# A change to a kernel

A Trainium2 kernel in Tile. Each change is traced through the code before it is run; then its result is given, and at the end why.

## The inputs

From the reference program:

~~~python
D_MODEL = 1024
BATCH = 1
SEQ = 2048
DEPTH = 1
DEC_BATCH = 1
DEC_SEQ = 64
PAST_LEN = 4096
CHUNK = 64
D_MIX = D_MODEL
D_DELTA = D_MIX // 2
D_POOL = D_MIX - D_DELTA
N_DHEADS = 4
HEAD_DIM = D_DELTA // N_DHEADS
D_QKV = 3 * D_DELTA
CONV_W = 4
POOL_WINDOWS = (2, 4, 8, 16)
N_POOL_GROUPS = len(POOL_WINDOWS)
POOL_GROUP = D_POOL // N_POOL_GROUPS
POOL_HIST = max(POOL_WINDOWS) - 1
D_IN = D_QKV + D_DELTA + 2 * N_DHEADS + D_POOL
D_FF = -(-8 * D_MODEL // (3 * 256)) * 256
EPS = 1e-6
kernel_name = "hybrid_gdn_pool_stream_step"
_drawn_inputs = setup_inputs
def setup_inputs(seed: int = 0) -> dict:
    key = jax.random.key(seed)
    ks = jax.random.split(key, 24)
    nrm = lambda k, shape, s: jax.random.normal(k, shape, jnp.float32) * s
    dt = jnp.exp(jax.random.uniform(ks[8], (DEPTH, N_DHEADS), jnp.float32, np.log(1e-3), np.log(0.1)))
    return {
        "x_prompt": nrm(ks[0], (BATCH, SEQ, D_MODEL), 1.0),
        "x_sample": nrm(ks[1], (DEC_BATCH, DEC_SEQ, D_MODEL), 1.0),
        "state_conv": nrm(ks[2], (DEPTH, DEC_BATCH, CONV_W - 1, D_QKV), 1.0),
        "state_delta": nrm(ks[3], (DEPTH, DEC_BATCH, N_DHEADS, HEAD_DIM, HEAD_DIM), 0.3),
        "state_pool": nrm(ks[4], (DEPTH, DEC_BATCH, POOL_HIST, D_POOL), 1.0),
        "norm1_w": 1.0 + nrm(ks[5], (DEPTH, D_MODEL), 0.05),
        "w_in": nrm(ks[6], (DEPTH, D_MODEL, D_IN), D_MODEL ** -0.5),
        "conv_w": nrm(ks[7], (DEPTH, CONV_W, D_QKV), CONV_W ** -0.5),
        "a_log": jnp.log(jax.random.uniform(ks[9], (DEPTH, N_DHEADS), jnp.float32, 1.0, 16.0)),
        "dt_bias": dt + jnp.log(-jnp.expm1(-dt)),
        "onorm_w": 1.0 + nrm(ks[10], (DEPTH, HEAD_DIM), 0.05),
        "pool_w": nrm(ks[11], (DEPTH, N_POOL_GROUPS, POOL_GROUP, POOL_GROUP), POOL_GROUP ** -0.5),
        "pool_scale": 1.0 + nrm(ks[12], (DEPTH, D_POOL), 0.1),
        "w_out": nrm(ks[13], (DEPTH, D_MIX, D_MODEL), D_MIX ** -0.5),
        "norm2_w": 1.0 + nrm(ks[14], (DEPTH, D_MODEL), 0.05),
        "w_gate": nrm(ks[15], (DEPTH, D_MODEL, D_FF), D_MODEL ** -0.5),
        "w_up": nrm(ks[16], (DEPTH, D_MODEL, D_FF), D_MODEL ** -0.5),
        "w_down": nrm(ks[17], (DEPTH, D_FF, D_MODEL), D_FF ** -0.5),
        "normf_w": 1.0 + nrm(ks[18], (D_MODEL,), 0.05),
    }
def setup_inputs(seed=0):
    import zlib
    import numpy as np
    out = dict(_drawn_inputs(seed))
    spreads = {}
    factors = {'onorm_w': 2.68}
    for name, (base, spread) in spreads.items():
        noise = np.random.default_rng([zlib.crc32(name.encode()), seed]).standard_normal(out[name].shape)
        drawn = base * np.exp(spread * noise) if base else spread * noise
        out[name] = __import__('jax').numpy.asarray(drawn.astype(out[name].dtype))
    for name, factor in factors.items():
        out[name] = (out[name] * factor).astype(out[name].dtype)
    return out
~~~

## The kernel

This version passes the check below. Parts that the changes do not touch are left out, as marked.

~~~python
import collections
import heapq
from contextlib import ExitStack
import concourse.bass as bass
import concourse.tile as tile
from concourse import mybir
from concourse._compat import with_exitstack
F16 = mybir.dt.float16
BF16 = mybir.dt.bfloat16
F32 = mybir.dt.float32
F32R = mybir.dt.float32r
AF = mybir.ActivationFunctionType
ALU = mybir.AluOpType
PSUM = bass.MemoryType.PSUM
DRAM = bass.MemoryType.DRAM
P = 128
D = 1024
KT = D // P
SEQ = 2048
DEC = 64
NTOK = SEQ + DEC
C = 128
# ... lines 23 to 25 left out
WIN = (2, 4, 8, 16)
HP = 15
PB = (512, 512, 512, 512)
NB = tuple(n + (DEC if j == 0 else 0) for j, n in enumerate(PB))
T0 = tuple(sum(NB[:j]) for j in range(len(NB)))
NBLK = len(PB)
MB = max(NB)
# ... lines 33 to 39 left out
PX = PB[0] + 2 * HP + DEC
# ... lines 41 to 52 left out
class Machine:
# ... lines 54 to 58 left out
        self.tiles, self.slots, self.queue, self.parked, self.later, self.early = {}, {}, {}, {}, {}, 0
        self.free = {e: 0.0 for e in ("tensor", "vector", "scalar", "gpsimd", "sync")}
        self.last, self.at, self.calm = None, 0.0, 0
# ... lines 62 to 67 left out
    def span(ap):
# ... lines 69 to 72 left out
        if ap.space == DRAM:
            W = t.shape[-1]
            row, lo = divmod(off, W)
            rows = sum((c - 1) * (st // W) for st, c in pat if st >= W)
            cols = sum((c - 1) * st for st, c in pat if st < W)
            return t.name, row, row + rows + 1, ((lo * size, (lo + cols + 1) * size),)
        W = pat[0][0]
        row, lo = divmod(off, W)
# ... lines 81 to 87 left out
    def note(self, eng, name, args, kw):
        op = Op()
        op.eng, op.call, op.rank, self.n = eng, (name, args, kw), self.n - self.boost, self.n + 1
        op.preds, op.reads, op.succs, op.ready, op.order = {}, set(), [], 0.0, self.n
        op.ldw, op.start, op.tiles = 0.0, None, []
# ... lines 93 to 96 left out
        for x, w in aps:
# ... lines 98 to 105 left out
            for r in wr + rd if w else wr:
                if r[3] is not op and r[0] < p1 and p0 < r[1] and any(a < d and c < b for a, b in r[2] for c, d in runs):
                    op.preds[id(r[3])] = r[3]
                    if not w:
                        op.reads.add(id(r[3]))
            if w:
                gone = lambda r: p0 <= r[0] and r[1] <= p1 and all(any(c <= a and b <= d for c, d in runs) for a, b in r[2])
                wr[:] = [r for r in wr if not gone(r)]
                rd[:] = [r for r in rd if not gone(r)]
# ... lines 115 to 121 stand in the diff
        else:
            self.slots.setdefault(tag, [0.0] * bufs)
        self.queue.setdefault(tag, collections.deque()).append(name)
    def cost(self, op, name, out, ins):
        n = 1
        for d in out.shape[1:]:
# ... lines 128 to 145 left out
        ps = any(x.space == PSUM for x in ins + [out])
# ... lines 147 to 165 left out
    def issue(self):
# ... lines 167 to 172 left out
        def free(op):
            for nm in op.tiles:
                if not self.tiles[nm][1]:
                    self.parked.setdefault(nm, []).append(op)
                    return serve(self.tiles[nm][0])
            heapq.heappush(wait[op.eng], (op.ready, op.order, op))
# ... lines 179 to 185 stand in the diff
                at, self.tiles[nm][1] = heapq.heappop(self.slots[tag]), True
                for op in self.parked.pop(nm):
                    op.ready = max(op.ready, at)
# ... lines 189 to 205 left out
        while len(out) < len(ops):
            best = None
            for e in self.free:
# ... lines 209 to 214 left out
                elif wait[e]:
# ... lines 216 to 306 left out
        late = SLACK if q.eng == "tensor" and p.eng != "sync" and q.order > self.second else 0.0
# ... lines 308 to 310 left out
        self.machine, self.eng = machine, eng
# ... lines 312 to 314 left out
    def __init__(self, machine, pool, early=False, behind=False):
        self.machine, self.pool, self.early, self.behind = machine, pool, early, behind
    def tile(self, shape, dtype, tag, name=None, bufs=1):
        t = self.pool.tile(shape, dtype, tag=tag, name=name, bufs=bufs)
        self.machine.tile(t.tensor.name, (id(self.pool), tag), bufs, self.early, self.behind)
        return t
@with_exitstack
def hybrid_kernel(ctx, tc, a, o):
    nc = machine = Machine(tc.nc)
    act = nc.scalar.activation
    tt = nc.vector.tensor_tensor
    ts = nc.vector.tensor_scalar
    stt = nc.vector.scalar_tensor_tensor
# ... lines 328 to 331 left out
    def mm(out, lhsT, rhs, start, stop, **kw):
        nc.tensor.matmul(out, lhsT, rhs, start=start, stop=stop, **kw)
        n = 1
        for d in out.shape[1:]:
            n *= d
        cost(n, rhs.dtype)
# ... lines 338 to 340 left out
    class Chain:
        def __init__(self, gen, after=0.0, hot=False):
            self.gen, self.at, self.gate, self.done, self.hot = gen, clock["pe"] + after, None, False, hot
            chains.append(self)
        def step(self):
# ... lines 346 to 380 left out
        return Pool(machine, where.enter_context(tc.tile_pool(name=name, bufs=1, **kw)), early, behind)
    cpool, wpool, opool = pool("cpool"), pool("wpool"), pool("opool")
    dpool = ctx.enter_context(tc.tile_pool(name="dpool", bufs=1, space=DRAM))
    psp = pool("psp", space=PSUM)
    banks = []
    bp = pool("bp")
    p1 = ExitStack()
    cp1, gp = pool("cp1", p1, True), pool("gp", p1, True)
    x2d = dpool.tile([KT, P, NTOK], F32, tag="x2d", name="x2d")
    wpd = dpool.tile([KT, P, 512], F32, tag="wpd", name="wpd")
# ... lines 391 to 396 stand in the diff
        if banks:
            banks.append(banks.pop(0))
        tag, n = banks[-1] if banks else ("mm", PSM)
        return psp.tile([P, 512], F32, tag=tag, name=name, bufs=n)
    psg = psmm
    def bank(i, name):
        return psp.tile([P, 512], F32, tag=f"b{i}", name=name, bufs=1)
    x0 = [opool.tile([P, 4, NB[0]], F32, tag="op", name=f"x0_{i}", bufs=2) for i in range(2)]
    S0 = (0, NB[0] // 2), (NB[0] // 2, NB[0] // 2)
    for lo, n in S0:
        for i in range(2):
            nc.sync.dma_start(out=x0[i][:, :, lo : lo + n],
# ... lines 409 to 417 stand in the diff
    nc.vector.memset(onec, 1.0)
    qeps = cpool.tile([P, 1], F32, tag="qeps", name="qeps")
    nc.vector.memset(qeps, P * EPS * EPS)
    nw = cpool.tile([P, 3 * KT], F32, tag="nw", name="nw")
    nc.sync.dma_start(out=nw, in_=a["nw"])
    n1w, n2w, nfw = (nw[:, i * KT : (i + 1) * KT] for i in range(3))
    groups, f0 = [], 0
# ... lines 425 to 435 stand in the diff
        for m in range(KT // 2 * G // 4):
            dindex[f0, m] = len(dindex)
    dscale = cpool.tile([P, 2, len(dindex)], F32, tag="dscale", name="dscale")
    def scale_of(out, squares, n, top, ps, tag="sqb"):
# ... lines 440 to 455 stand in the diff
    def with_pres(j, keys):
        out = []
        for i, key in enumerate(keys):
            out.append(key)
            if i in PRE_AT.get(j, ()) and pres:
# ... lines 461 to 467 stand in the diff
            plan += win[:at] + ([("wout", m) for m in range(KT)] if j else []) + win[at:]
        else:
            plan += win[:1]
            for h in range(NH):
# ... lines 472 to 478 stand in the diff
              for f0, G in groups for m in range(KT // 2 * G // 4)}
    summed = {(groups[gi][0], m) for gi in PRE[0] for m in range(KT // 2)}
# ... lines 481 to 484 left out
    order = []
# ... lines 486 to 498 left out
    ready, due, stored = [], [], set()
# ... lines 500 to 502 left out
    def wtiles(nm, second=False, dt=F32R, pair=False):
        pool, x = (wq["pool"], "2") if second else (wpool, "")
        at = state["at"]
        return (lambda: pool.tile([P, 512], F32, tag="wraw" + x, name=f"wr{nm}_{at}", bufs=6 if second else 4),
                lambda: pool.tile([P, 2, 2, 512] if pair else [P, 2, 512], dt, tag="wsp" + x, name=f"ws{nm}_{at}", bufs=4))
    def wsplit(t, raw, n=512, eng=None):
        nc.scalar.copy(t[:, 0, :n], raw[:, :n])
        (eng or nc.vector).tensor_tensor(out=t[:, 1, :n], in0=raw[:, :n], in1=t[:, 0, :n].bitcast(F32), op=ALU.subtract)
    def prep():
        key = plan[state["at"]]
        state["at"] += 1
        if key[0] == "pre":
# ... lines 515 to 530 stand in the diff
                raw, t = (f() for f in wtiles(f"p{i}"))
# ... lines 532 to 544 stand in the diff
        elif key[0] == "dn":
            _, m, f0, G = key
            raw, parts = (f() for f in wtiles("d", m % 2 == 0))
            nc.sync.dma_start(out=raw[:, : G * P], in_=a["wd"][m][:, f0 * P : (f0 + G) * P])
            wsplit(parts, raw, G * P, nc.vector)
        elif key[0] == "pd":
            key = ("ds", *key[1:])
            prep_down(key, *key[1:])
            return
        elif key[0] == "ds":
            parts = prep_down(key, *key[1:])
        else:
            parts = prep_strassen(key)
# ... lines 558 to 565 left out
    def prep_strassen(key):
# ... lines 567 to 569 left out
        raw, t = {}, {}
# ... lines 571 to 574 left out
        if key in stored:
# ... lines 576 to 578 left out
        sq = cpool.tile([P, 4], F32, tag="sq", name=f"sq{f}", bufs=2)
        junk = junk16()
        for i, (nm, src) in enumerate((("11", "11"), ("S1", "21"), ("22", "22"), ("12", "12"))):
            raw[nm] = wq["pool"].tile([P, 512], F32, tag="graw", name=f"gr{nm}_{f}", bufs=4) if f % 2 else wtiles(nm)[0]()
            nc.sync.dma_start(out=raw[nm], in_=q[src])
            act(junk, raw[nm], AF.Square, accum_out=sq[:, i : i + 1])
        if not wscale:
# ... lines 586 to 592 stand in the diff
            raw[nm] = wtiles(nm, True)[0]()
        gt = nc.gpsimd.tensor_tensor
        gt(out=raw["S3"], in0=raw["11"], in1=raw["S1"], op=ALU.subtract)
        gt(out=raw["S1"], in0=raw["S1"], in1=raw["22"], op=ALU.add)
        gt(out=raw["S2"], in0=raw["S1"], in1=raw["11"], op=ALU.subtract)
        gt(out=raw["S4"], in0=raw["12"], in1=raw["S2"], op=ALU.subtract)
        kept = []
        for i, nm in enumerate(FW):
            if i % 2 == 0:
                kept.append((gsd[i][f], new(i)))
            hi, lo = t[nm][:, 0], t[nm][:, 1]
            act(hi, raw[nm], AF.Copy, scale=s)
# ... lines 605 to 610 stand in the diff
            act(junk, x, AF.Square, accum_out=sq[:, i : i + 1])
        return sq
    def down_scale(f, m, sq):
        i = dindex[f, m]
        scale_of(dscale[:, 0, i : i + 1], sq, 2, 2.0**13, psp.tile([P, 512], F32, tag="mm", name=f"wd{f}_{m}", bufs=PSM))
        nc.vector.reciprocal(dscale[:, 1, i : i + 1], dscale[:, 0, i : i + 1])
        return dscale[:, 0, i : i + 1]
    def split16(hi, lo, x, scale):
        act(hi, x, AF.Copy, scale=scale)
        stt(lo, x, scale, hi, ALU.mult, ALU.subtract)
    def pre_sums(f, m):
# ... lines 622 to 629 left out
        scale = down_scale(f, m, two_squares(f"p{f}_{m}", *whole, stage.bitcast(BF16)[:, :512]))
# ... lines 631 to 635 left out
        for j, (two, parts) in enumerate((((ll, lr), stage), ((tl, tr), pr.bitcast(F16)))):
# ... lines 637 to 640 left out
    def prep_down(key, m, f0, G):
        n, M, t = G // 2 * P, 4 // G, {}
        tiles = [wtiles(f"d{i}", i == 1, F16, True)[1]() for i in range(2)]
# ... lines 644 to 648 left out
        kept = dparts[f0, m]
        if key in stored:
# ... lines 651 to 653 left out
        if (f0, m) in summed:
            i = dindex[f0, m]
            scale = dscale[:, 0, i : i + 1]
# ... lines 657 to 664 left out
        parts = lambda t: t.rearrange("p (m c) -> p m c", m=M)
        left, right = (lambda t: parts(t)[:, :, :n]), (lambda t: parts(t)[:, :, n:])
        top, low = (wtiles(f"d{i}")[0]() for i in "tl")
        for raw, m0 in ((top, m * M), (low, m * M + KT // 2)):
            nc.sync.dma_start(out=parts(raw), in_=a["wd"][m0 : m0 + M, :, f0 * P : (f0 + G) * P].rearrange("m p c -> p m c"))
        scale = down_scale(f0, m, two_squares(f"d{f0}_{m}", top, low, junk16()))
# ... lines 671 to 676 left out
        for part, raw in zip(quad, (top, s31, s24, right(low))):
            if raw.shape != part[:, 0].shape:
                hi, lo = (parts(part[:, q]) for q in range(2))
            else:
                hi, lo = part[:, 0], part[:, 1]
# ... lines 682 to 689 left out
    def weights(*key):
        weights_ahead()
        k, hl = ready.pop(0)
        assert k == key, (k, key)
        return hl
    def dense(ps, w, acts, lo, n, at=lambda k: (k // 4, k % 4), first=True, last=True):
# ... lines 696 to 702 left out
    def product(nm, w, acts):
        ps = psg(nm)[:, :N2]
        for i, t in enumerate(acts):
            ks = slice(i * P, (i + 1) * P)
            for q, (wi, ai) in enumerate(((0, 0), (0, 1), (1, 0))):
                mm(ps, w[:, wi, ks], t[:, ai, :], start=(i == 0 and q == 0), stop=(i == len(acts) - 1 and q == 2))
            pump()
# ... lines 710 to 723 stand in the diff
                if not self.dec:
                    return [(0, 0, self.PB, 0)]
                cut = S0[1][0]
                return [(0, 0, cut, 0), (1, 0, self.PB - cut, cut), (1, self.PB - cut, DEC, sample)]
            self.segs, self.psegs = segs(SO), segs(PSO)
            self.YW = SO + DEC if self.dec else self.PB
            self.PW = HP + (PSO + DEC if self.dec else self.PB)
    def stream_x(src, nm, t0, tag="xs"):
# ... lines 732 to 739 left out
        mm(ps, ones_r, hi, start=True, stop=False)
        mm(ps, ones_r, lo, start=False, stop=True)
    def rstd(tag, r, src, subs, pool, ttag, tbufs, eng, psg=psmm, pace=None):
        for lo, n in subs:
            rs = r[:, lo : lo + n]
            for k in range(KT):
# ... lines 746 to 748 left out
                else:
                    sq = pool.tile([P, n], F32, tag=ttag, name=f"sq{k}{tag}{lo}", bufs=tbufs)
# ... lines 751 to 755 left out
            two = [pool.tile([P, n], F32R, tag=ttag, name=f"{nm}{tag}{lo}", bufs=tbufs)[:, :n] for nm in ("hi", "lo")]
# ... lines 757 to 763 left out
    def norm_stats(B):
# ... lines 765 to 768 left out
        if B.j == 0:
            for _ in rstd("n1_0", B.r, from_x0, S0, gp, "ext", 4, nc.gpsimd, lambda name: bank(0, name)):
                pass
        else:
            Chain(rstd(f"n1_{B.j}", B.r, stream_x(a["xT"], "xa", B.t0), [(0, B.NB)], gp, "ext", 4, nc.gpsimd))
    def room(tiles, n):
        if n == MB:
            return tiles, []
# ... lines 777 to 784 stand in the diff
            sl = slice(lo, lo + n)
            for k in range(KT):
                w, h = n1w[:, k : k + 1], B.h[k][1]
                if B.j == 0:
                    t = from_x0(k, lo, n)
                    act(h[:, 0, sl], t, AF.Copy, scale=w)
# ... lines 791 to 813 stand in the diff
            for m, w, pss in zip(ms, ws, out):
                for (lo, n), ps in zip(B.subs, pss):
                    for k in ks:
                        one_k(B, m, w[k // 4], ps[:, :n], k, slice(lo, lo + n))
                        pump()
        return out if len(ms) > 1 else out[0]
    def one_k(B, m, w, ps, k, sl):
# ... lines 821 to 824 left out
        else:
            cross = (ps, w[:, 1, c], t[:, 1, sl], False, False)
            both = (ps, w[:, 0, c], t[:, 0, sl], k == 0, k == KT - 1)
            for x in (both, cross) if k == 0 else (cross, both):
                mm(*x)
    B = Block(0)
    norm_apply(B)
    for _ in range(PREPS):
        prep()
# ... lines 834 to 840 stand in the diff
        names[nm] = consts[:, at : at + w]
        at += w
    assert at == CW
    ident, convw, onw, psc = names["ident"], names["convw"].rearrange("p (m t) -> p m t", t=4), names["onw"], names["psc"]
    pcnt = names["pcnt"].rearrange("p (g t) -> p g t", t=16)
    poolw = names["poolw"].rearrange("p (g t) -> p g t", t=P)
    sgn, dtb, alog = names["sgn"], names["dtb"][:64], names["alog"][:64]
# ... lines 848 to 884 left out
    class Front:
# ... lines 886 to 902 left out
        def rowmm(self, ps):
            G = self.B.Ghl
# ... lines 905 to 916 left out
            gt = lambda shape, dt, t, bufs, n="": gp.tile(shape, dt, tag=t, name=f"{t.split('_')[0]}{n}_{tag}", bufs=bufs)
# ... lines 918 to 1020 left out
    class Head:
# ... lines 1022 to 1029 left out
        def norm(self, W, po, qsq):
            osq = gp.tile([P, 512], F32, tag="osq", name=f"osq_{self.tag}", bufs=3)
# ... lines 1032 to 1035 left out
            hi = gp.tile([P, 512], F32R, tag="osq", name=f"hi_{self.tag}", bufs=3)
            lo = gp.tile([P, 512], F32R, tag="osq", name=f"lo_{self.tag}", bufs=3)
# ... lines 1038 to 1044 left out
            qsq = gp.tile([P, 512], F32, tag="osq", name=f"qsq_{self.tag}", bufs=3)
# ... lines 1046 to 1051 left out
        def prompt(self):
# ... lines 1053 to 1056 left out
            for f in self.f:
                yield lambda: f.done
                for c in range(2):
# ... lines 1060 to 1072 left out
                    stt(S, S, f.EL[:, c], pk[:, 2 * P : 3 * P], ALU.mult, ALU.add)
                    yield LAT_D
                f.used = True
            osq = yield from self.norm(512, po, qsq)
            if B.kept:
# ... lines 1078 to 1084 stand in the diff
            qsq = self.squares(2 * C)
            half = [(c, i, slice(i * DEC, (i + 1) * DEC), 2 * c + i) for c in range(2) for i in range(2)]
            vnm = gp.tile([P, PX], F32, tag="ext", name=f"vnm_{tag}", bufs=4)[:, :512].rearrange(
# ... lines 1088 to 1114 left out
            osq = yield from self.norm(2 * C, po, qsq)
            split4(self.B.o4, slice(PB[0], MB), osq[:, : 2 * C].rearrange("p (h n) -> p h n", n=DEC))
    def rows(B, pab):
        j, YW, nch = B.j, B.YW, B.nch
        Ghl = B.Ghl = gp.tile([P, SO + P], F32R, tag="Ghl", name=f"Ghl{j}", bufs=2)
        EC = B.EC = gp.tile([P, 4, 16], F32, tag="EC", name=f"EC{j}", bufs=2)
        xr = gp.tile([64, YX], F32, tag="w2", name=f"xr{j}", bufs=2)
# ... lines 1122 to 1131 stand in the diff
        act(er[:, :YW], xr[:, :YW], AF.Abs)
        act(er[:, :YW], er[:, :YW], AF.Exp, scale=-1.0)
        act(er[:, :YW], er[:, :YW], AF.Ln, bias=onec[:64])
        stt(er[:, :YW], xr[:, :YW], 0.0, er[:, :YW], ALU.max, ALU.add)
        Rt = gp.tile([P, SO + P], F32, tag="w2", name=f"Rt{j}", bufs=2)
# ... lines 1137 to 1140 left out
        for lo, n in chunks:
            nc.vector.tensor_tensor_scan(Rt[0:4, lo : lo + n], ones[0:4, :n], Rt[0:4, lo : lo + n], 0.0,
                                         ALU.mult, ALU.add)
        for c, (lo, n) in enumerate(chunks):
# ... lines 1145 to 1150 left out
        for c, (lo, n) in enumerate(chunks):
# ... lines 1152 to 1168 left out
        act(E, Yt, AF.Exp, scale=-1.0)
        act(E, E, AF.Ln, bias=onec)
        act(E, E, AF.Exp, scale=-1.0)
        tt(Yt, Yt, E, ALU.mult)
    def head_project(B, h, first=None):
# ... lines 1174 to 1179 left out
        Yi = [y[:, : B.PB] for y in Ya]
        hs = slice(h * DEC, (h + 1) * DEC)
        Si = [stash[i // 2][:, i % 2, hs] for i in range(4)]
        for i in range(3):
            m = 4 * i + h
            ext = gp.tile([P, PX], F32, tag="ext", name=f"ext{j}_{m}", bufs=4)
# ... lines 1186 to 1192 stand in the diff
            for t in range(1, 4):
                stt(y, ext[:, t : t + B.YW], convw[:, m, t : t + 1], y, ALU.mult, ALU.add)
            if B.dec:
# ... lines 1196 to 1202 stand in the diff
        if B.dec and h == NH - 1:
            for i, Yt in enumerate(stash):
                silu(Yt.rearrange("p i n -> p (i n)"), f"s{i}")
            out.append(Head("s", B, None, *stash))
        return out
    def pool_group(B, g, pp):
        j, PW, win = B.j, B.PW, WIN[g]
# ... lines 1210 to 1216 stand in the diff
            nx = gp.tile([P, PX], F32, tag="pw", name=f"pw{j}_{g}_{step}", bufs=2)
            lo = 2 * step - 1
            nc.gpsimd.tensor_tensor(out=nx[:, lo:PW], in0=cur[:, lo:PW], in1=cur[:, lo - step : PW - step],
                                    op=ALU.add)
            cur, step = nx, 2 * step
        dd = gp.tile([P, PX], F32, tag="pw", name=f"pd{j}_{g}", bufs=2)
        stt(dd[:, HP:PW], cur[:, HP:PW], 1.0 / win, pe[:, HP:PW], ALU.mult, ALU.subtract)
        if j == 0:
            tt(dd[:, HP : HP + 16], cur[:, HP : HP + 16], pcnt[:, g, :], ALU.mult)
            tt(dd[:, HP : HP + 16], dd[:, HP : HP + 16], pe[:, HP : HP + 16], ALU.subtract)
        yield 8.0
        if B.kept:
            nc.sync.dma_start(out=od[4 + g], in_=dd[:, HP:PW])
# ... lines 1230 to 1236 stand in the diff
            for i in range(2):
                t = wpool.tile([P, 512], F32, tag="xs", name=f"fw{g}_{i}", bufs=XBUFS["xs"])
                sl = slice(4 * i, 4 * i + 4)
                t3 = t.rearrange("p (m c) -> p m c", c=P)
                nc.sync.dma_start(out=t3, in_=a["wout"][sl, :, (4 + g) * P : (5 + g) * P].rearrange("m p c -> p m c"))
                yield 4.0
                ps = psg(f"fp{g}_{i}")
                mm(ps, poolw[:, g, :], t, start=True, stop=True)
# ... lines 1245 to 1251 stand in the diff
        for gs in ((0,), (1,), (2,), (3,)) if B.dec else groups:
            pps = project(B, *(17 + g for g in gs))
            for g, pp in zip(gs, pps if len(gs) > 1 else (pps,)):
# ... lines 1255 to 1264 stand in the diff
                for part in (acts[:4], acts[4:]) if len(ms) > 1 else (acts,):
# ... lines 1266 to 1276 stand in the diff
        src = stream_x(a["xT"], "xc", B.t0, "xc")
        ps = {}
        for m, p in LASTO:
            if p:
                ps[m] = bank(m - 3, f"pz{B.j}_{m}") if 3 <= m < 6 else psmm(f"pz{B.j}_{m}")
            w = weights("wl", m, p)
# ... lines 1283 to 1289 stand in the diff
        yield from rstd(f"n2_{b}", r, src, SUBS2, pool, tag, tbufs, nc.gpsimd)
        yield 4.0
        gt = nc.gpsimd.tensor_tensor
# ... lines 1293 to 1327 left out
    for j in range(NBLK):
        first = None
        if j:
# ... lines 1331 to 1336 stand in the diff
        blocks.append(B)
        nxt = Block(j + 1) if j + 1 < NBLK else None
        B.heads, B.pools = [], []
        if prev is None or nxt is None:
            new_o(B)
# ... lines 1342 to 1364 left out
        prev, B = B, (nxt if nxt is not None else B)
    hq = {}
    def load_h(b, names):
        for nm in names:
            for k in range(4):
# ... lines 1370 to 1375 left out
                nc.scalar.copy(t[:, 0], raw)
                (nc.gpsimd if b and k in HPOOL else nc.vector).tensor_tensor(
                    out=t[:, 1], in0=raw, in1=t[:, 0], op=ALU.subtract)
# ... lines 1379 to 1390 stand in the diff
    hA = [bp.tile([P, 12, 2, N2], F16, tag=f"h{i}", name=f"hA{i}") for i in range(2)]
    for i in range(24):
        hq.setdefault(FH[i // 4], []).append(hA[i // 12][:, i % 12])
# ... lines 1394 to 1397 left out
    for nm, t in (("cprompt", hist[:, :, 0]), ("pprompt", phist[:, :, 0]), ("csamp", hist[:, :, 1]), ("psamp", phist[:, :, 1])):
# ... lines 1399 to 1401 left out
    machine.second = len(machine.ops)
# ... lines 1403 to 1414 left out
    def final_norm(b, ys):
        for i in range(2):
            rf = cpool.tile([P, TB2], F32, tag="r", name=f"rf{b}_{i}")
            src = lambda k, *_: ys[k][:, i]
# ... lines 1419 to 1424 left out
        lo = b * TB2 + i * N2
# ... lines 1426 to 1428 left out
        lo, n = ENDS[i]
# ... lines 1430 to 1446 left out
        ps = psg(f"rpnf{b}_{i}")[:, :n]
        mm(ps, ones, rf, start=True, stop=False)
        mm(ps, ones, sq, start=False, stop=True)
        act(rf, ps, AF.Ln, bias=epsc, scale=1.0 / D)
        if i:
            act(ps, rf, AF.Exp, scale=-0.5)
        act(rf, rf, AF.Exp, scale=-0.5)
# ... lines 1454 to 1468 left out
        machine.boost = HURRY
        what(*args)
        machine.boost = 0
# ... lines 1472 to 1476 left out
        raw = f2.tile([P, 2, N2], F32, tag="hr", name=f"hr{tag}", bufs=HRAW)
        if f == groups[gi][0] and not plain(b, gi):
            esq[b, gi] = f2.tile([P, 8], F32, tag="esq", name=f"esq{tag}", bufs=2)
        def add(ps, nw, nh, first=False):
# ... lines 1481 to 1486 left out
        neg, inv = (wscale[0][:, i, f : f + 1] for i in (1, 2))
# ... lines 1488 to 1534 left out
        scale_of(c, esq.pop((b, gi))[:, : 2 * G], 2 * G, 2.0**13, psp.tile([P, 512], F32, tag="mm", name=f"ec{b}_{gi}", bufs=PSM), "sqe")
# ... lines 1536 to 1554 left out
    def down_strassen(b, gi, hs, ys):
        f0, G = groups[gi]
        M = 4 // G
# ... lines 1558 to 1578 left out
    h3, ys, esq, einv = {}, {}, {}, {}
# ... lines 1580 to 1626 left out
PSM = 3
# ... lines 1628 to 1647 left out
STATS0 = 0
ODB = 200
PREPS = 1
# ... lines 1651 to 1658 stand in the diff
HPOOL = (0, 1, 2, 3)
LAT_LOAD = 0.6
CALM = 9
WAIT_STAT = 8.46
CONSTS = (("ident", 128), ("convw", 48), ("onw", 1), ("psc", 4), ("pcnt", 64), ("poolw", 512), ("sgn", 1),
          ("dtb", 1), ("alog", 1), ("sel12", 12), ("sel", 4), ("sconv", 72), ("spool", 120), ("sdelta", 512))
def _layout(inp):
# ... lines 1666 to 1675 left out
    def tiles(w):
        K, M = w.shape
# ... lines 1678 to 1682 left out
    cols = [ab]
# ... lines 1684 to 1687 left out
    r["win"] = tiles(np.concatenate(cols, axis=1))
    r["wout"] = tiles(g["w_out"][0])
# ... lines 1690 to 1730 left out
    for gi, win in enumerate(WIN):
# ... lines 1732 to 1750 left out
    for name, shape in _OUTS.items():
# ... lines 1752 to 1762 left out
~~~

## The check

Each version is built for the chip and then run in the instruction-level simulator with its race detector on. The run must end, and the outputs must be finite and agree with the reference within bounds. A version can fail by a data race, a semaphore race, a deadlock, NaN or inf, wrong values, a read of memory that it has not written, or a refusal by the build. The simulator fills memory that was never written with NaN and refuses most reads of bytes that still belong to an earlier tile. Tile gives a tile its slot at its first write; tiles of one tag take their slots in the order in which the code first writes them, while other ready work may be reordered; a deadlock over slots is found when the kernel is built. The race detector takes semaphore waits and drains, with what follows from them, as order. Queue order serves between TensorE's matmuls and transposes, except in the row-tile case below; on another engine it does not order a compute instruction's write after an earlier compute instruction's read, whatever the distance. It also counts as data races, when nothing orders them, two engines on one PSUM bank and 32-partition quadrant, reads included; two matmuls from different row tiles of one tiling mode into one bank and quadrant; and two Pool instructions in which different Q7 cores both read or both write the same 16 partitions, the cores being counted from each operand's start partition. A wait on an engine's compute instruction covers its earlier compute instructions. Most reads of SBUF or PSUM bytes last written under another tensor's name are refused, padding included.

## Change 1, to the kernel above

~~~diff
--- before.py
+++ after.py
@@ -115,7 +115,7 @@
             (wr if w else rd).append((p0, p1, runs, op))
         self.ops.append(op)
     def tile(self, name, tag, bufs, early, behind):
-        self.tiles[name] = [tag, False, 0, 0.0, early]
+        self.tiles[name] = [tag, False, 0, 0.0, early, self.n]
         if behind:
             self.slots.setdefault(tag, [])
             self.later[tag] = bufs
@@ -179,7 +179,8 @@
         def serve(tag):
             q = self.queue[tag]
             nm = next((nm for nm in (q if tag[1] == "mm" else list(q)[:1]) if nm in self.parked), None)
-            if nm and nm is not q[0] and len(self.slots[tag]) < 2 and self.parked[nm][0].order > self.second:
+            if nm and nm is not q[0] and len(self.slots[tag]) < 2 and (
+                    self.parked[nm][0].order > self.second or self.tiles[nm][5] - self.tiles[q[0]][5] > FAR):
                 return
             if nm and self.slots[tag]:
                 q.remove(nm)
@@ -391,6 +392,8 @@
     od = dpool.tile([KT, P, PB[-2]], F32, tag="od", name="od")
     wsd = {"win": dpool.tile([21, 2, P, 1024], F32, tag="wnd", name="wnd"),
            "wout": dpool.tile([KT, 2, P, 1024], F32, tag="wod", name="wod")}
+    w16 = {"win": dpool.tile([21, P, 2048], F16, tag="wn16", name="wn16"),
+           "wout": dpool.tile([KT, P, 2048], F16, tag="wo16", name="wo16")}
     gsd = {i: dpool.tile([NF, P, 2048 if i < 6 else 1024], F16, tag=f"g{i}", name=f"g{i}") for i in range(0, 7, 2)}
     hpd = dpool.tile([NB2, 7, 4, P, N2], F32, tag="hpd", name="hpd")
     def psmm(name):
@@ -409,9 +412,10 @@
                               in_=a["xT"][4 * i : 4 * i + 4, :, lo : lo + n].rearrange("k p t -> p k t"))
     CW = a["consts"].shape[1]
     consts = cp1.tile([P, CW], F32, tag="consts", name="consts")
-    ones_r = cpool.tile([P, P], F32R, tag="ones", name="ones")
-    ones = ones_r.bitcast(F32)
-    nc.vector.memset(ones, 1.0)
+    one = cpool.tile([P, 1], F32R, tag="ones", name="ones")
+    nc.vector.memset(one.bitcast(F32), 1.0)
+    ones_r = one.to_broadcast([P, P])
+    ones = one.bitcast(F32).to_broadcast([P, P])
     epsc = cpool.tile([P, 1], F32, tag="epsc", name="epsc")
     nc.vector.memset(epsc, EPS)
     onec = cpool.tile([P, 1], F32, tag="onec", name="onec")
@@ -425,11 +429,16 @@
     for G in FGROUPS:
         groups.append((f0, G))
         f0 += G
-    ones_b = cpool.tile([P, P], BF16, tag="onesb", name="onesb")
+    ones_b = cpool.tile([P, 1], BF16, tag="onesb", name="onesb")
     nc.vector.memset(ones_b, 1.0)
     tiny = cpool.tile([P, 1], F32, tag="tiny", name="tiny")
     nc.vector.memset(tiny, TINY)
-    nscale = cpool.tile([P, 1], F32, tag="nscale", name="nscale")
+    nscale = cpool.tile([P, 4], F32, tag="nscale", name="nscale")
+    n1s = cpool.tile([P, KT], F32, tag="n1s", name="n1s")
+    pscale = cpool.tile([P, 2, 21 + KT], F32, tag="pscale", name="pscale")
+    winv, oinv = pscale[:, 1, :21], pscale[:, 1, 21:]
+    oscale = cpool.tile([P, 6], F32, tag="oscale", name="oscale")
+    psq = cpool.tile([P, 2, 21], F32, tag="psq", name="psq")
     wscale = []
     dindex = {}
     for f0, G in groups:
@@ -440,16 +449,28 @@
         cols = (cpool if tag == "sqb" else wq["pool"]).tile([P, 8], BF16, tag=tag, name=f"{tag}{machine.n}", bufs=2)[:, :n]
         nc.vector.tensor_copy(cols, squares[:, :n])
         for i in range(n):
-            mm(ps[:, :1], ones_b, cols[:, i : i + 1], start=i == 0, stop=i == n - 1)
+            mm(ps[:, :1], ones_b.to_broadcast([P, P]), cols[:, i : i + 1], start=i == 0, stop=i == n - 1)
         act(out, ps[:, :1], AF.Ln, bias=tiny, scale=1.0 / top**2)
         act(out, out, AF.Exp, scale=-0.5)
         bits = out.bitcast(mybir.dt.int32)
         nc.vector.tensor_single_scalar(bits, bits, 0x7F800000, ALU.bitwise_and)
-    def weigh_norm():
-        sq = cpool.tile([P, 4], F32, tag="sq", name="sqn", bufs=2)
-        act(dscale[:, 0, :KT], n2w, AF.Square, accum_out=sq[:, :1])
-        scale_of(nscale, sq[:, :1], 1, 2.0**13 / D**0.5, bank(0, "nscale"))
-        ts(n2w, n2w, nscale, None, ALU.mult)
+    def weigh_norms():
+        for i, (w, to, top) in enumerate(((n1w, n1s, 2.0**15), (n2w, n2w, 2.0**13))):
+            sq = cpool.tile([P, 4], F32, tag="sq", name=f"sqn{i}", bufs=2)
+            act(dscale[:, 0, :KT], w, AF.Square, accum_out=sq[:, :1])
+            scale_of(nscale[:, i : i + 1], sq, 1, top / D**0.5, bank(0, f"nscale{i}"))
+            ts(to, w, nscale[:, i : i + 1], None, ALU.mult)
+    def most(out, w, scale, ps):
+        t = psq[:, 0, : w.shape[1]]
+        sq = cpool.tile([P, 4], F32, tag="sq", name=f"sqm{machine.n}", bufs=2)
+        act(t, w, AF.Square, scale=scale)
+        act(t, t, AF.Square)
+        act(t, t, AF.Square, accum_out=sq[:, :1])
+        cols = cpool.tile([P, 8], BF16, tag="sqb", name=f"sqm{machine.n}", bufs=2)[:, :1]
+        nc.vector.tensor_copy(cols, sq[:, :1])
+        mm(ps[:, :1], ones_b.to_broadcast([P, P]), cols, start=True, stop=True)
+        act(out, ps[:, :1], AF.Ln, bias=tiny)
+        act(out, out, AF.Exp, scale=0.25)
     plan, pres = [], []
     for gi, (f0, G) in enumerate(groups):
         pres += [("pre", f0, m) for m in range(KT // 2) if gi in PRE[0]]
@@ -461,7 +482,7 @@
                 out.append(pres.pop(0))
         return out
     for j in range(NBLK):
-        win = [("win", m) for m in range(21)]
+        win = [("hw", "win", m) if j >= J16 else ("win", m) for m in range(21)]
         base = len(plan)
         at = 5 + 4 * OUT_AFTER
         if j < NBLK - 1:
@@ -472,7 +493,7 @@
                 plan += win[1 + 4 * h : 5 + 4 * h] + [win[17 + g] for gs in LASTPOOLS.get(h, ()) for g in gs]
         plan[base:] = with_pres(j, plan[base:])
     assert not pres
-    plan += [("wout", m, 0) for m in range(KT)]
+    plan += [("hw", "wout", m) for m in range(KT)]
     LASTO = ([(m, p) for ms in (range(6), range(6, KT)) for p in (1, 0) for m in ms])
     plan += [("wl", m, p) for m, p in LASTO]
     dparts = {(f0, m): [dpool.tile([P, w], F16, tag=f"dn{i}_{f0}_{m}", name=f"dn{i}_{f0}_{m}") for i, w in enumerate((2048, 1536))]
@@ -515,16 +536,22 @@
             if not state.get("sampled"):
                 return plan.insert(next(i for i in range(state["at"], len(plan)) if plan[i][0] != "pre") + 1, key)
             return pre_sums(*key[1:])
-        if key in stored and key[0] in wsd:
+        if key[0] == "hw":
+            t = wtiles("p", False, F16, True)[1]()
+            if key in stored:
+                nc.sync.dma_start(out=t.rearrange("p i q n -> p (i q n)"), in_=w16[key[1]][key[2]])
+            else:
+                convert(key, t)
+            parts = [t[:, i] for i in range(2)]
+        elif key in stored and key[0] in wsd:
             parts = []
             for i in range(2):
                 t = wtiles(f"p{i}")[1]()
                 nc.sync.dma_start(out=flat(t), in_=wsd[key[0]][key[1], i])
                 parts.append(t)
         elif key[0] == "wl":
-            raw, parts = (f() for f in wtiles("l"))
-            nc.sync.dma_start(out=raw, in_=wpd[key[1]] if key[2] else a["wout"][key[1]][:, :512])
-            wsplit(parts, raw)
+            parts = wtiles("l", False, F16, True)[1]()[:, 0]
+            nc.sync.dma_start(out=parts.rearrange("p q n -> p (q n)"), in_=w16["wout"][key[1]][:, 1024 * key[2] : 1024 * key[2] + 1024])
         elif key[0] in ("win", "wout"):
             parts = []
             for i in range(2):
@@ -532,13 +559,11 @@
                 src = a[key[0]][key[1]][:, 512 * i : 512 * i + 512]
                 nc.sync.dma_start(out=raw, in_=wpd[key[1]] if key[0] == "wout" and i else src)
                 if key == ("win", 0):
-                    r3, h3, l3 = (x.rearrange("p (k c) -> p k c", c=P) for x in (raw, t[:, 0], t[:, 1]))
-                    nc.gpsimd.memset(l3[:, :, 64:].bitcast(F32), 0.0)
-                    nc.scalar.copy(l3[:, :, :64], r3[:, :, :64])
-                    nc.scalar.copy(h3[:, :, :64], r3[:, :, :64])
-                    tt(h3[:, :, 64:], r3[:, :, 64:], l3[:, :, :64].bitcast(F32), ALU.subtract)
+                    columns_ab(raw, t, nc.scalar.copy, lambda lo, x, hi: tt(lo, x, hi.bitcast(F32), ALU.subtract))
                 else:
                     wsplit(t, raw)
+                if key[0] == "win":
+                    act(raw, raw, AF.Square, accum_out=psq[:, i, key[1] : key[1] + 1])
                 parts.append(t)
             if len(key) == 2:
                 due.append((key, [(wsd[key[0]][key[1], i], t) for i, t in enumerate(parts)]))
@@ -586,7 +611,7 @@
             wscale.append(wq["pool"].tile([P, 3, NF], F32, tag="wscale", name="wscale"))
         s, neg, inv = (wscale[0][:, i, f : f + 1] for i in range(3))
         scale_of(s, sq, 4, 2.0**13, psp.tile([P, 512], F32, tag="mm", name=f"ws{f}", bufs=PSM))
-        ts(neg, s, nscale, -1.0, ALU.mult, ALU.mult)
+        ts(neg, s, nscale[:, 1:2], -1.0, ALU.mult, ALU.mult)
         nc.vector.reciprocal(neg, neg)
         ts(inv, neg, -1.0, None, ALU.mult)
         for nm in ("S3", "S2", "S4"):
@@ -605,6 +630,67 @@
             stt(lo, raw[nm], s, hi, ALU.mult, ALU.subtract)
         due.append((key, kept))
         return t
+    def columns_ab(raw, t, high, low):
+        r3, h3, l3 = (x.rearrange("p (k c) -> p k c", c=P) for x in (raw, t[:, 0], t[:, 1]))
+        nc.gpsimd.memset(l3[:, :, 64:].bitcast(F32) if t.dtype == F32R else l3[:, :, 64:], 0.0)
+        high(l3[:, :, :64], r3[:, :, :64])
+        high(h3[:, :, :64], r3[:, :, :64])
+        low(h3[:, :, 64:], r3[:, :, 64:], l3[:, :, :64])
+    def convert(key, t):
+        _, nm, m = key
+        raws = []
+        for i in range(2):
+            raw = wtiles(f"p{i}")[0]()
+            nc.sync.dma_start(out=raw, in_=wpd[m] if nm == "wout" and i else a[nm][m][:, 512 * i : 512 * i + 512])
+            raws.append(raw)
+        if nm == "win":
+            scale = pscale[:, 0, m : m + 1]
+        else:
+            sq = two_squares(f"c{nm}{m}", *raws, t[:, 1, 1].bitcast(BF16))
+            scale, inv = (pscale[:, j, 21 + m : 22 + m] for j in range(2))
+            scale_of(scale, sq, 2, 2.0**15, psp.tile([P, 512], F32, tag="mm", name=f"wc{nm}{m}", bufs=PSM))
+            nc.vector.reciprocal(inv, scale)
+        for i, raw in enumerate(raws):
+            if (nm, m) == ("win", 0):
+                columns_ab(raw, t[:, i], lambda hi, x: act(hi, x, AF.Copy, scale=scale),
+                           lambda lo, x, hi: stt(lo, x, scale, hi, ALU.mult, ALU.subtract))
+            else:
+                split16(t[:, i, 0], t[:, i, 1], raw, scale)
+        due.append((key, [(w16[nm][m], t.rearrange("p i q n -> p (i q n)"))]))
+    def win_scales():
+        cols = gp.tile([P, 2, 21], BF16, tag="cols", name="cols")
+        nc.vector.tensor_copy(cols, psq)
+        ps = psp.tile([P, 512], F32, tag="mm", name="wscales", bufs=PSM)[:, :21]
+        for i in range(2):
+            mm(ps, ones_b.to_broadcast([P, P]), cols[:, i], start=i == 0, stop=i == 1)
+        for i, lo, step in ((0, 4, 4), (1, 17, 1)):
+            act(psq[:, 1, :4], ps[:, lo : lo + 3 * step + 1 : step], AF.Copy, accum_out=oscale[:, i : i + 1])
+        scale = pscale[:, 0, :21]
+        act(scale, ps, AF.Ln, bias=tiny, scale=1.0 / 2.0**30)
+        act(scale, scale, AF.Exp, scale=-0.5)
+        bits = scale.bitcast(mybir.dt.int32)
+        nc.vector.tensor_single_scalar(bits, bits, 0x7F800000, ALU.bitwise_and)
+        ts(winv, scale, nscale[:, :1], None, ALU.mult)
+        nc.vector.reciprocal(winv, winv)
+    def out_scale():
+        zs, pl, n1, on, c, inv = (oscale[:, i : i + 1] for i in range(6))
+        scale_on = nscale[:, 2:3]
+        sq = cpool.tile([P, 4], F32, tag="sq", name="sqon", bufs=2)
+        act(sq[:, 1:2], onw, AF.Square, accum_out=sq[:, :1])
+        ps = psp.tile([P, 512], F32, tag="mm", name="oscale", bufs=PSM)
+        scale_of(scale_on, sq, 1, 1.0, ps)
+        for out, w, scale in ((n1, n1w, nscale[:, :1]), (on, onw, scale_on)):
+            most(out, w, scale, ps)
+            nc.vector.reciprocal(nscale[:, 3:], scale)
+            ts(out, out, nscale[:, 3:], nscale[:, 3:], ALU.mult, ALU.mult)
+        ts(on, on, zs, float(P), ALU.mult, ALU.mult)
+        stt(on, pl, 4.0, on, ALU.mult, ALU.add)
+        tt(on, on, n1, ALU.mult)
+        act(c, on, AF.Ln, bias=tiny, scale=D / 2.0**30)
+        act(c, c, AF.Exp, scale=-0.5)
+        bits = c.bitcast(mybir.dt.int32)
+        nc.vector.tensor_single_scalar(bits, bits, 0x7F800000, ALU.bitwise_and)
+        nc.vector.reciprocal(inv, c)
     def two_squares(name, top, low, junk):
         sq = cpool.tile([P, 4], F32, tag="sq", name=f"sq{name}", bufs=2)
         for i, x in enumerate((top, low)):
@@ -710,14 +796,14 @@
         return ps
     def split(dst, sl, src):
         nc.scalar.copy(dst[:, 0, sl], src)
-        tt(dst[:, 1, sl], src, dst[:, 0, sl].bitcast(F32), ALU.subtract)
+        tt(dst[:, 1, sl], src, dst[:, 0, sl].bitcast(F32) if dst.dtype == F32R else dst[:, 0, sl], ALU.subtract)
     class Block:
         def __init__(self, j):
             self.j, self.t0, self.NB, self.PB = j, T0[j], NB[j], PB[j]
             self.dec = j == 0
             self.o = None
             self.spare = self.o_spare = []
-            self.kept = j == NBLK - 2
+            self.kept, self.last, self.f16 = j == NBLK - 2, j == NBLK - 1, j >= J16
             self.nch = self.PB // C
             self.subs = S0 if self.dec else ((0, self.NB),)
             def segs(sample):
@@ -777,8 +863,13 @@
         flat = [t.rearrange("p k q n -> p (k q n)") for t in tiles]
         return [t[:, : 8 * n].rearrange("p (k q n) -> p k q n", k=4, q=2) for t in flat], [t[:, 8 * n : 8 * n + 512] for t in flat]
     def norm_apply(B):
-        hh, B.spare = room([bp.tile([P, 4, 2, MB], F32R, tag=f"h{i}", name=f"h{i}_{B.j}") for i in range(2)], B.NB)
-        B.h = [(k, hh[k // 4][:, k % 4]) for k in range(KT)]
+        if B.f16:
+            t = bp.tile([P, 9216], F16, tag=f"h{(B.j + 1) % 2}", name=f"h_{B.j}")
+            hh = t[:, : 16 * B.NB].rearrange("p (k q n) -> p k q n", k=KT, q=2)
+            B.h = [(k, hh[:, k]) for k in range(KT)]
+        else:
+            hh = room([bp.tile([P, 4, 2, MB], F32R, tag=f"h{i}", name=f"h{i}_{B.j}") for i in range(2)], B.NB)[0]
+            B.h = [(k, hh[k // 4][:, k % 4]) for k in range(KT)]
         src = stream_x(a["xT"], "xb", B.t0)
         machine.boost = BOOST
         for lo, n in S0 if B.j == 0 else [(0, B.NB)]:
@@ -791,23 +882,23 @@
                     stt(h[:, 1, sl], t, w, h[:, 0, sl].bitcast(F32), ALU.mult, ALU.subtract)
                 else:
                     t = src(k, lo, n)
-                    stt(t, t, w, B.r[:, sl], ALU.mult, ALU.mult)
+                    stt(t, t, n1s[:, k : k + 1] if B.f16 else w, B.r[:, sl], ALU.mult, ALU.mult)
                     split(h, sl, t)
             if B.j == lo == 0:
                 machine.boost = 2 * BOOST
                 prep()
                 machine.boost = BOOST
         machine.boost = 0
-    def evict(B, dst, pp, p, b, n):
+    def evict(B, m, dst, pp, p, b, n):
         machine.boost = HURRY
         if B.j == 0:
             lo = B.subs[p][0] + b
             tt(dst, pp[p][:, b : b + n], B.r[:, lo : lo + n], ALU.mult)
         else:
-            nc.scalar.copy(dst, pp[p][:, b : b + n])
+            act(dst, pp[p][:, b : b + n], AF.Copy, scale=winv[:, m : m + 1] if B.f16 else 1.0)
         machine.boost = 0
     def project(B, *ms):
-        ws = [weights("win", m) for m in ms]
+        ws = [weights("hw", "win", m) if B.f16 else weights("win", m) for m in ms]
         out = [[bank(("ok", (1, 2))[m][i], f"pp{m}_{i}") if B.j == 0 and m < 2 else psmm(f"pp{B.j}_{m}_{lo}")
                 for i, (lo, n) in enumerate(B.subs)] for m in ms]
         for ks in (range(4), range(4, KT)) if len(ms) > 1 else (range(KT),):
@@ -834,7 +925,7 @@
     norm_stats(B)
     weights_ahead()
     nc.sync.dma_start(out=consts, in_=a["consts"])
-    weigh_norm()
+    weigh_norms()
     names = {}
     at = 0
     for nm, w in CONSTS:
@@ -1078,7 +1169,7 @@
                 nc.sync.dma_start(out=od[h], in_=osq)
                 return
             yield lambda: B.o is not None
-            split(B.o[h], slice(0, 512), osq)
+            split_o(B, h, slice(0, 512), osq)
         def sample(self):
             f, tag = self.f[0], self.tag
             po, pk = bank("o", f"po_{tag}"), bank("k", f"pk_{tag}")
@@ -1122,10 +1213,14 @@
         er = gp.tile([64, YX], F32, tag="w2", name=f"er{j}", bufs=2)
         if B.dec:
             nc.gpsimd.memset(xr, 0.0)
+        sg = sgn
+        if B.f16:
+            sg = gp.tile([P, 1], F32, tag="sgs", name=f"sgs{j}", bufs=1)
+            tt(sg, sgn, winv[:, :1], ALU.mult)
         for i, b, n, dst in B.segs:
             x, lo = xr[:, dst : dst + n], B.subs[i][0] + b
-            act(x, pab[i][:64, b : b + n], AF.Identity, scale=sgn[:64], bias=0.0 if j == 0 else dtb)
-            stt(x, pab[i][64:, b : b + n], sgn[64:], x, ALU.mult, ALU.add)
+            act(x, pab[i][:64, b : b + n], AF.Identity, scale=sg[:64], bias=0.0 if j == 0 else dtb)
+            stt(x, pab[i][64:, b : b + n], sg[64:], x, ALU.mult, ALU.add)
             if j == 0:
                 tt(x, x, B.r[:64, lo : lo + n], ALU.mult)
                 ts(x, x, dtb, None, ALU.add)
@@ -1186,7 +1281,7 @@
             history(B, hist[:, m], ext, 0, SO, False)
             pp = first if first and i == 0 else project(B, 1 + 4 * h + i)
             for p, b, n, dst in B.segs:
-                evict(B, ext[:, 3 + dst : 3 + dst + n], pp, p, b, n)
+                evict(B, 1 + 4 * h + i, ext[:, 3 + dst : 3 + dst + n], pp, p, b, n)
             history(B, hist[:, m], ext, B.PB, SO + DEC - B.PB, True)
             y = Ya[i][:, : B.YW]
             act(y, ext[:, : B.YW], AF.Copy, scale=convw[:, m, 0:1])
@@ -1196,7 +1291,7 @@
                 nc.scalar.copy(Si[i], y[:, SO:])
         pp = project(B, 4 + 4 * h)
         for p, b, n, dst in B.segs:
-            evict(B, Yi[3][:, dst : dst + n] if dst < B.PB else Si[3], pp, p, b, n)
+            evict(B, 4 + 4 * h, Yi[3][:, dst : dst + n] if dst < B.PB else Si[3], pp, p, b, n)
         for i, Yt in enumerate(Yi):
             silu(Yt, f"{i}_{j}_{h}")
         out = [Head(f"p{j}_{h}_", B, h, Yqk, Yvz)]
@@ -1210,7 +1305,7 @@
         pe = gp.tile([P, PX], F32, tag="ext", name=f"pe{j}_{g}", bufs=4)
         history(B, phist[:, g], pe, 0, PSO, False)
         for p, b, n, dst in B.psegs:
-            evict(B, pe[:, HP + dst : HP + dst + n], pp, p, b, n)
+            evict(B, 17 + g, pe[:, HP + dst : HP + dst + n], pp, p, b, n)
         history(B, phist[:, g], pe, B.PB, PSO + DEC - B.PB, True)
         cur, step = pe, 1
         while step < win:
@@ -1230,7 +1325,7 @@
             return
         yield lambda: B.o is not None
         for s0, sn, dst in [(0, B.PB, 0)] + ([(B.PB, DEC, PSO)] if B.dec else []):
-            split(B.o[4 + g], slice(s0, s0 + sn), dd[:, HP + dst : HP + dst + sn])
+            split_o(B, 4 + g, slice(s0, s0 + sn), dd[:, HP + dst : HP + dst + sn])
     def fold_pool():
         for g in range(4):
             ts(poolw[:, g, :], poolw[:, g, :], psc[:, g : g + 1], None, ALU.mult)
@@ -1245,7 +1340,17 @@
                 nc.scalar.copy(t, ps)
                 nc.sync.dma_start(out=wpd[sl, :, g * P : (g + 1) * P].rearrange("m p c -> p m c"), in_=t3)
                 yield LAT_APPLY
+    def split_o(B, k, sl, x):
+        if B.f16:
+            split16(B.o[k][:, 0, sl], B.o[k][:, 1, sl], x, oscale[:, 4:5])
+        else:
+            split(B.o[k], sl, x)
     def new_o(B, pool=None, tag="op", bufs=2):
+        if B.f16:
+            t = (pool or opool).tile([P, 9216], F16, tag=tag, name=f"op_{B.j}", bufs=bufs)
+            t = t[:, : 16 * B.NB].rearrange("p (k q n) -> p k q n", k=KT, q=2)
+            B.o, B.o_spare = [t[:, k] for k in range(KT)], []
+            return
         four, B.o_spare = room([(pool or opool).tile([P, 4, 2, MB], F32R, tag=tag or f"h{1 - k}", name=f"op{k}_{B.j}", bufs=bufs) for k in range(2)], B.NB)
         B.o, B.o4 = [four[k // 4][:, k % 4] for k in range(KT)], four[0]
     def pools(B, groups=((0,), (1,), (2, 3))):
@@ -1255,10 +1360,11 @@
                 B.pools.append(Chain(pool_group(B, g, pp)))
     def out_proj(B):
         acts = [(k, B.o[k]) for k in (4, 5, 6, 7, 0, 1, 2, 3)]
-        late = [0] if B.kept else []
         src = stream_x(a["xT"], "xc", B.t0, "xc")
         for ms in ((0, 1), *((m,) for m in range(2, KT))) if B.kept else ((m,) for m in range(KT)):
-            ws = [weights("wout", m, *late) for m in ms]
+            ws = [weights("hw", "wout", m) if B.f16 else weights("wout", m) for m in ms]
+            for m in ms if B.f16 else ():
+                ts(oinv[:, m : m + 1], oinv[:, m : m + 1], oscale[:, 5:], None, ALU.mult)
             for lo, n in B.subs:
                 xs = [src(m, lo, n) for m in ms]
                 pss = [psmm(f"pz{B.j}_{m}_{lo}") for m in ms]
@@ -1266,11 +1372,14 @@
                     for w, ps in zip(ws, pss):
                         dense(ps, w, part, lo, n, first=part[0] is acts[0], last=part[-1] is acts[-1])
                 for m, x, ps in zip(ms, xs, pss):
-                    add_x(B, m, x, ps[:, :n], lo)
+                    add_x(B, m, x, ps[:, :n], lo, oinv[:, m : m + 1] if B.f16 else None)
         B.o_spare = []
-    def add_x(B, m, x, ps, lo):
+    def add_x(B, m, x, ps, lo, inv=None):
         machine.boost = HURRY
-        tt(x, ps, x, ALU.add)
+        if inv is None:
+            tt(x, ps, x, ALU.add)
+        else:
+            stt(x, ps, inv, x, ALU.mult, ALU.add)
         machine.boost = 0
         nc.sync.dma_start(out=x2d[m, :, B.t0 + lo : B.t0 + lo + x.shape[-1]], in_=x)
     def out_proj_last(B):
@@ -1283,7 +1392,7 @@
             acts = [(k, B.o[4 * p + k]) for k in range(4)]
             dense(ps[m], [w], acts, 0, B.NB, lambda k: (0, k), first=p == 1, last=p == 0)
             if not p:
-                add_x(B, m, src(m, 0, B.NB), ps[m][:, : B.NB], 0)
+                add_x(B, m, src(m, 0, B.NB), ps[m][:, : B.NB], 0, oinv[:, m : m + 1])
     def stats2(b, pool, tag, tbufs):
         r = cpool.tile([P, TB2], F32, tag="r", name=f"r{b}")
         src = stream_x(x2d, f"xd{b}_", TB2 * b)
@@ -1331,6 +1440,10 @@
             pab, first = project(B, 0, 1)
         else:
             pab = project(B, 0)
+        if j == NBLK - 1:
+            out_scale()
+        if j == 1:
+            win_scales()
         machine.boost = HOT_ROWS
         rows(B, pab)
         machine.boost = 0
@@ -1379,12 +1492,12 @@
                 yield LAT_LOAD
     last_prev = blocks[-2]
     drain(lambda: all(g.done for g in last_prev.heads) and all(c.done for c in last_prev.pools))
-    new_o(last_prev, bp, None, 1)
+    new_o(last_prev, bp, f"h{last_prev.j % 2 ^ 1}", 1)
     machine.boost = ODB
     for k in (4, 5, 6, 7, 0, 1, 2, 3):
         t = wpool.tile([P, 512], F32, tag="xc", name=f"od{k}", bufs=XBUFS["xc"])
         nc.sync.dma_start(out=t, in_=od[k])
-        split(last_prev.o[k], slice(0, last_prev.NB), t)
+        split_o(last_prev, k, slice(0, last_prev.NB), t)
     machine.boost = 0
     out_proj(last_prev)
     stats0.wait()
@@ -1651,8 +1764,10 @@
 HURRY = 400
 STORE = 300e3
 SLACK = 0.6
+FAR = 100000
 TINY = 1e-30
 HRAW = 6
+J16 = 2
 PREP_AT = {0: (0, 0), 1: (0, 1), 2: (0, 2), 3: (0, 3), 7: (4, 0), 9: (4, 1)}
 PACE = 0.8
 HOT_ROWS = BOOST
~~~

### Trace

1. Hunks in order.
- `Machine.tile` stores `self.n` as a sixth field; `serve` compares it with `FAR`.
- DRAM tiles `w16` are added: 21 and 8 rows of [P, 2048] F16.
- `ones_r`, `ones` and `ones_b` become [P, 1] columns with stride-0 broadcasts.
- `nscale` grows to 4 columns. `n1s`, `pscale`, `oscale` and `psq` are new in cpool.
- `weigh_norm` becomes `weigh_norms`; `most` is new.
- The plan gets `("hw", "win", m)` for j = 2, 3 and `("hw", "wout", m)` for block 2. "wl" reads `w16`.
- `prep` gains "hw", `columns_ab` and a Square of each raw win tile.
- `convert`, `win_scales` and `out_scale` are new.
- Blocks with `f16` take one F16 tile for h (tag h0 or h1) and one for o.
- `evict`, `rows`, `add_x` and both out projections apply inverse scales, and `split_o` applies the scale `oscale[:, 4:5]`.

2. Can the `FAR` test stall an "mm" slot? It returns only if a parked tile was created more than 100000 notes after the head of the queue. `self.n` grows by one per noted op. A projection of one m in one block is 8 x 3 = 24 matmuls, so 21 m in 4 blocks give about 2000. The whole op count cannot be formed from the printed lines, but 100000 looks out of scale. The visible accesses to `self.tiles[nm]` are by index, so a sixth field does not disturb them.

3. Broadcast ones. The matmul stationary is [P, P] with column step 0. The Trainium skill's TensorE page allows fast weight load for column steps from -1023 to 1024 elements, and 0 lies inside. `ones[0:4, :n]` in the scan reads a step-0 row of chunk length. The single column is memset through the F32 view before any use. Lines 81 to 87 of `span` are left out; the printed part takes `W = pat[0][0]` = 1, as for the older [P, 1] tiles.

4. Space. Padded to 32 B, ones goes from 512 to 32 and onesb from 256 to 32, freeing 704. n1s 32, pscale 256 (232 used), oscale 32 and psq 192 (168 used) add 512. gp gains cols 96 and sgs 32. The net is -64 B. The F16 h and o tiles are 9216 x 2 = 18432 B; the old [4, 2, MB = 576] fp32 tiles are 4 x 2 x 576 x 4 = 18432 B. An F16 `wsp` is 2 x 2 x 512 x 2 = 4096 B, equal to 2 x 512 x 4.

5. Plan against consumers. j = 0 and 1 use `("win", m)`. For j = 1 and 2 the plan carries `("wout", m)`, which serves blocks 0 and 1, both not f16. After the loop come `("hw", "wout", 0..7)`, popped by block 2 as (0, 1), 2, ..., 7. Then "wl" follows `LASTO`. `project` pops `weights("hw", "win", m)` for j >= 2. The keys agree.

6. Is `pscale` written before `convert` reads it? `win_scales` is called at j = 1 right after the first projection. The first hw key stands after the rest of block 1's win and wout keys. `weights_ahead` keeps at most `AHEAD` + 1 = 4 keys in `ready`, so preparation cannot run twenty keys ahead. `psq` is complete, since all 21 win keys of j = 0 pass `act(raw, raw, AF.Square, accum_out=psq[...])`. `cols` copies `psq` before `psq[:, 1, :4]` becomes scratch.

7. Does `win_scales` select the right columns? Slices 4:17:4 give 4, 8, 12, 16, the z tiles at 4 + 4h; 17:21 are the pool tiles. `scale` = 2^15 / Frobenius norm, cut to a power of two. A tile of norm about 11.3 gives 2048, and an entry of 1/32 becomes 64. Rounding of the squares to bf16 moves the bound by well under 1 %, far from 65504.

8. Can h overflow? `n1s` = n1w x 2^15 / (sqrt(D) |n1w|), cut. With |x r| <= 32 and n1w_k <= |n1w|, the product is at most 2^15. `winv` = 1 / (scale x nscale0) removes both factors; `evict` applies it to every q, k, v, z and pool tile, and `sg` applies it to tile 0 before `dtb` is added. That order is right.

9. Can o overflow with `onorm_w` times 2.68? `most` forms (sum (w s)^8)^(1/4) = s^2 |w|_8^2, and the two factors 1/s remove s^2. For onw: sum of squares about 920, s = 2^-5, (0.084)^8 about 2.4e-9, sum about 3e-7, far above TINY; the result is about 24. Then 24 x 512 x 128 = 1.6e6, plus 4 x 512, times n1 about 5.8 and D, gives about 9.4e9, whose root is 97000; c = 0.34, cut to 0.25. The bound is |o| <= sqrt(128) onw |z| with |z| <= sqrt(D) n1 |W|, and the pool's difference takes the factor 4. So |o c| <= 2^15. Underflow: o near 1 becomes 0.25, and the low half resolves about 6e-8, a relative 2.4e-7. Neither end loses the result.

10. Order of `out_scale`. Block 3 calls it after `project(B, 0)` and before its heads and pools exist. Block 2's outputs go to `od` unscaled and are split by `split_o` after the loop. So `oscale[:, 4:5]` is always written first. The scratch `psq[:, 0, :8]` is no longer needed for scales by then.

11. Is `oinv` multiplied once? `convert` writes the reciprocal while preparing wout m. `out_proj` multiplies by `oscale[:, 5:]` once per m, outside the `B.subs` loop. `out_proj_last` reuses the product and does not multiply again. Both blocks share weights and c, so one value serves both.

12. `convert` on wout: junk squares go to `t[:, 1, 1]`, which `split16` overwrites afterwards. Layout (i q n): half i occupies columns 1024 i to 1024 i + 1023. "wl" reads `1024 * key[2]`, and half 1 came from `wpd`, as before. `dense` indexes `(0, k)` with `B.o[4 * p + k]`. That matches.

13. Does "wl" read `w16` before the store? It has no `key in stored` test. Every wout key precedes it, and m = 6 comes only after 12 wl keys. The flush of `due` is in left-out lines, as is whether it accepts an already flat view, so these stay open but carry no printed evidence of a fault.

14. `columns_ab`: in F32R the lambda bitcasts `hi`; in F16 `stt(lo, x, scale, hi)` gives the remainder. The zeroed 64 columns are memset in the tile's dtype, on SBUF.

15. h slots. Block 2 uses h1 and block 3 h0. `last_prev.j % 2 ^ 1` parses as (2 % 2) ^ 1 = 1, so the late o lands on h1, where block 2's own h is finished; block 3's h on h0 is not displaced. `spare` stays [] as block 0's already did.

16. Slot cycle on "mm"? At j = 1, pab and first hold two of PSM = 3 slots if they use that tag. `wscales` depends only on `psq`, and the release of pab in `rows` does not need it. At j = 3, `oscale` needs onw, n1w and earlier sums; pab's readers need `winv` only. In `convert`, the wc matmul needs the squares of the raw weights, and their junk output needs the `wsp` tile `t`. No cycle appears.

17. Operand legality. `add_x` takes PSUM, an SBUF [P, 1] scalar and SBUF x: one PSUM tensor. F16 meets F16 in each hw matmul. GpSimd touches no PSUM.

18. Weighing. No fault was found. The riskiest new access is the "wl" load from `w16`, ordered behind the wout stores by the plan and DRAM tracking; the o range is closed by `act(c, on, AF.Ln, bias=tiny, scale=D / 2.0**30)`. Hidden flush code and scheduling leave some doubt. The forecast is a pass.

Verdict before the run: it passes the check (chance of passing: 75 in 100).

### Result

The version passed the check. It also gave the right result on a Trainium2 chip.

## Why change 1 passed

A near version produced NaN or inf:

~~~text
NonfiniteError: wsd0_169_3342 has 65489 nonfinite elements, 99.92828369140625%
~~~

From that version to this one:

~~~diff
--- before.py
+++ after.py
@@ -462,5 +462,5 @@
             ts(to, w, nscale[:, i : i + 1], None, ALU.mult)
     def most(out, w, scale, ps):
-        t = dscale[:, 0, : w.shape[1]]
+        t = psq[:, 0, : w.shape[1]]
         sq = cpool.tile([P, 4], F32, tag="sq", name=f"sqm{machine.n}", bufs=2)
         act(t, w, AF.Square, scale=scale)
~~~

The place most easily broken is the scratch in `most`. The near version used `t = dscale[:, 0, : w.shape[1]]`. Row 0 of `dscale` also holds the down-projection scales: `down_scale` writes them for each "pre" key, and `prep_down` takes `scale = dscale[:, 0, i : i + 1]` for a pair in `summed`. `out_scale` calls `most` at the last block, so eighth powers replaced up to eight stored scales.

For `n1w` the scale is 2^15/32/32.04 = 31.96, cut to 16, and 16^8 = 4.3e9. A down weight has deviation 2816^-0.5 = 0.0188; times 4.3e9 it exceeds F16's range unless it is below about 1.5e-5. That leaves roughly 0.065 % of entries finite. The message's 65489 of 65536 leaves 47, or 0.072 %. Its tile `wsd0_169_3342` fits `wtiles(f"d{i}", ...)` in `prep_down`. That this pair is in `summed` is likely: `PRE` is not printed.

`t = psq[:, 0, : w.shape[1]]` avoids this. Apart from `most` itself, row 0 of `psq` is written only with block 0's win tiles and read by `nc.vector.tensor_copy(cols, psq)` at j = 1, before `out_scale`. `weigh_norms` may still use `dscale`, likely because it runs before any sums are stored. The rule comes from the code: scratch must hold no live value.

The trace in hindsight. Step 10 decided it: "The scratch `psq[:, 0, :8]` is no longer needed for scales by then." This is true, closed by the copy at j = 1 that step 6 quotes, though the trace ranked the "wl" load as riskier.

Step 2 is false in "8 x 3 = 24 matmuls, so 21 m in 4 blocks give about 2000": block 0 runs two `subs`, and `one_k`'s printed branch issues two per k. If that branch is tile 0's and the hidden one issues three, the count is (20 x 24 + 16) x 5 = 2480, still far below 100000.

Two details are also false, without effect on the verdict. Step 10 says that block 3 calls `out_scale` "after `project(B, 0)`", but for j > 0 the code runs `pab, first = project(B, 0, 1)`; the order that the step argues from stands. Step 14's "memset in the tile's dtype" holds for F16 only: an F32R tile is memset through `l3[:, :, 64:].bitcast(F32)`.

Steps 2, 3 and 13 leaned on left-out lines. The pass settles step 13's flush order and flat view, and step 16's slots, for this schedule.

To carry over. When a change calls a helper that borrows part of a persistent tile as scratch, list every later reader of those columns at the time of the call. An early call that was safe does not make a call in the last block safe.
